# A change to a kernel

A Trainium2 kernel in Tile. Each change is traced through the code before it is run; then its result is given, and at the end why.

## The inputs

From the reference program:

~~~python
D_MODEL = 2048
BATCH = 1
SEQ = 512
DEPTH = 1
N_MIXERS = 3
GRID_W = 64
BRANCH_W = D_MODEL
NORM_EPS = 1e-6
POOL_WINDOWS = (2, 4, 8, 16)
N_POOL_GROUPS = 4
POOL_GROUP_DIM = BRANCH_W // N_POOL_GROUPS
GLA_HEADS = 4
GLA_KEY_W = D_MODEL // 2
GLA_VAL_W = BRANCH_W
GLA_DK = GLA_KEY_W // GLA_HEADS
GLA_DV = GLA_VAL_W // GLA_HEADS
GLA_LOWRANK = 16
GLA_TAU = 16.0
GLA_CHUNK = 64
ATTN_HEAD_DIM = 128
ATTN_HEADS = BRANCH_W // ATTN_HEAD_DIM
ATTN_KV_HEADS = 4
ATTN_GROUP = ATTN_HEADS // ATTN_KV_HEADS
ATTN_Q_W = ATTN_HEADS * ATTN_HEAD_DIM
ATTN_KV_W = ATTN_KV_HEADS * ATTN_HEAD_DIM
ATTN_BLOCK = 128
ROPE_AXIS_DIM = ATTN_HEAD_DIM // 2
ROPE_THETA = 10000.0
HEAD_DIM = 64
A_Q_HEADS = 12
A_KV_HEADS = 4
A_GROUP = A_Q_HEADS // A_KV_HEADS
WINDOW = 128
BLOCK = 128
B_HEADS = 12
C_HEADS = 4
C_HEAD_DIM = 128
MEM_TOKENS = 256
N_BRANCHES = 3
A_WIDTH = A_Q_HEADS * HEAD_DIM
A_KV_WIDTH = A_KV_HEADS * HEAD_DIM
B_WIDTH = B_HEADS * HEAD_DIM
C_WIDTH = C_HEADS * C_HEAD_DIM
def setup_inputs(seed=0):
    out = dict(first_inputs(seed))
    for name, value in second_inputs(seed + 1).items():
        if name != "x":
            out[name + "_2"] = value
    return out
def setup_inputs(seed=0):
    import zlib
    import numpy as np
    out = dict(_drawn_inputs(seed))
    spreads = {}
    factors = {'b_mod': 4.053,
     'pool_scale': 2.941,
     'norm_gain_2': 8.0,
     'mem_norm_gain_2': 8.0,
     'q_gain_a_2': 8.0,
     'k_gain_a_2': 8.0,
     'sinks_a_2': 200.0,
     'q_gain_b_2': 8.0,
     'k_gain_b_2': 8.0,
     'q_gain_c_2': 8.0,
     'k_gain_c_2': 8.0}
    for name, (base, spread) in spreads.items():
        noise = np.random.default_rng([zlib.crc32(name.encode()), seed]).standard_normal(out[name].shape)
        drawn = base * np.exp(spread * noise) if base else spread * noise
        out[name] = __import__('jax').numpy.asarray(drawn.astype(out[name].dtype))
    for name, factor in factors.items():
        out[name] = (out[name] * factor).astype(out[name].dtype)
    return out
~~~

## The kernel

This version passes the check below. Parts that the changes do not touch are left out, as marked.

~~~python
import numpy as np
from contextlib import ExitStack
import concourse.bass as bass
import concourse.tile as tile
from concourse import mybir
F32 = mybir.dt.float32
F32R = mybir.dt.float32r
AF = mybir.ActivationFunctionType
ALU = mybir.AluOpType
AX = mybir.AxisListType
PSUM = bass.MemoryType.PSUM
P = 128
D = 2048
T = 512
NT = T // P
NK = D // P
MEM = 256
EPS = 1e-6
NEG = -1e30
POOL_WINDOWS = (2, 4, 8, 16)
SLOPES = [float(v) for v in np.exp2(np.float32(-8.0) * np.arange(1, 13, dtype=np.float32) / np.float32(12))]
R_BMOD, R_C, R_PS, R_NG, R_MG, R_QA, R_KA, R_QB, R_KB, R_QC, R_KC = 0, 48, 64, 80, 96, 112, 113, 114, 115, 116, 117
NROWS = 118
QA, KA, VA, ZA, QB, KB, VB, ZB, FB, GL = 0, 768, 1024, 1280, 2048, 2816, 3584, 4352, 5120, 6156
class Stream:
    def __init__(self, nc, plan, raw, hl, bufs, ahead):
        self.nc, self.plan, self.hlp = nc, plan, hl
        self.raw, self.bufs, self.out = raw, bufs, 0
        self.ahead = ahead
        self.nd = self.ns = 0
        self.raws, self.ready, self.queue = {}, [], []
        self.gemv = None
        self.more, self.made = None, 0
    def lend(self, pool):
        self.more, self.ahead = pool, self.ahead + 2
    def give_back(self):
        self.more, self.ahead = None, self.ahead - 2
    def _dma(self):
        pool, w, row0, kc, n, segs, key = self.plan[self.nd]
        raw = self.raw.tile([P, 1024], F32, tag="raw", name="raw")
        v = raw[:, : kc * n].rearrange("p (j n) -> p j n", n=n)
        for c0, m, d0 in segs:
            src = w[row0 : row0 + kc * P, c0 : c0 + m].rearrange("(j p) n -> p j n", p=P)
            self.nc.sync.dma_start(v[:, :, d0 : d0 + m], src)
        self.raws[self.nd] = v
        self.out += 1
        self.nd += 1
    def pump(self):
        while self.nd < len(self.plan) and self.out < self.bufs:
            self._dma()
    def _piece(self):
# ... lines 52 to 64 left out
        if key is None:
            kc, n = v.shape[1], v.shape[2]
            hlp = self.more if self.more is not None and self.made % 6 > 3 else self.hlp
            self.made += 1
            hi = hlp.tile([P, 512], F32R, tag="whi", name="whi")
            lo = hlp.tile([P, 512], F32R, tag="wlo", name="wlo")
# ... lines 71 to 81 left out
    def whole(self):
        self.pump()
        self.ns += 1
        return self.raws.pop(self.ns - 1)
    def done(self):
        self.out -= 1
        self.pump()
    def fill(self, n):
        while len(self.ready) < n and self._piece():
            pass
    def take(self, n=1):
        self.fill(n + self.ahead)
        r, self.ready = self.ready[:n], self.ready[n:]
        return r
def build(tc, nc, x, vecs, bgate, fg, sinks, bforget, w_mod, w_pin, w_grp, w_pout, mem, w_in, w_kv,
          w_ba, w_bb, w_bc, w_out, ident, tri, dmask, rel, csel, edge, out):
    es = ExitStack()
    with es:
        _build(es, tc, nc, x, vecs, bgate, fg, sinks, bforget, w_mod, w_pin, w_grp, w_pout, mem, w_in, w_kv,
               w_ba, w_bb, w_bc, w_out, ident, tri, dmask, rel, csel, edge, out)
def _build(es, tc, nc, x, vecs, bgate, fg, sinks, bforget, w_mod, w_pin, w_grp, w_pout, mem, w_in, w_kv,
           w_ba, w_bb, w_bc, w_out, ident, tri, dmask, rel, csel, edge, out):
    V, S, PE = nc.vector, nc.scalar, nc.tensor
    mult, add, sub, vmax, vmin = ALU.mult, ALU.add, ALU.subtract, ALU.max, ALU.min
    def r32(ap):
        return ap.bitcast(F32)
    plan = []
    def ent(w, kp, segs, n=512, kc=2, pool="S", key=None, row0=None):
        plan.append((pool, w, kp * kc * P if row0 is None else row0, kc, n, segs, key))
    for kp in range(8):
        for c in range(2):
            ent(w_kv, kp, [(512 * c, 512, 0)])
    for kp in range(8):
        ent(w_pin, kp, [(0, 512, 0)])
        ent(w_pin, kp, [(512, 384, 0)], n=384)
    shifts = [(k, c) for k in range(NK) for c in range(2)]
    def plan_shift(n):
        for k, c in shifts[:n]:
            ent(w_mod, 0, [(1024 * c, 1024, 0)], n=1024, kc=1, row0=k * P, key=("s", c, k))
        del shifts[:n]
    for r in range(2):
        ent(w_pin, 0, [(896, 128, 0)], n=128, kc=8, row0=1024 * r)
    plan_shift(2)
    GRP = {2: {2: (0, 0), 5: (0, 1)}, 3: {2: (1, 0), 5: (1, 1)}, 4: {3: (2, 0), 6: (2, 1)}, 5: {3: (3, 0), 6: (3, 1)}}
    def plan_group(w, segs, n=512, grp={}, gate=None, shift=0):
        for kp in range(8):
            if gate is not None:
                ent(w_mod, kp, [(4096 + 512 * gate, 512, 0)], key=("g", gate, kp))
            ent(w, kp, segs, n=n)
            plan_shift(shift)
            if kp in grp:
                ent(w_grp, 0, [(0, 512, 0)], row0=512 * grp[kp][0] + 256 * grp[kp][1])
    for g in range(2, 8):
        plan_group(w_pin, [(512 * g, 512, 0)], grp=GRP.get(g, {}), shift=2)
    for cg in range(4):
        plan_group(w_pout, [(512 * cg, 512, 0)], gate=cg)
    CG = [(5120, 346), (5466, 346), (5812, 344)]
    for c0, n in CG:
        plan_group(w_in, [(c0, n, 0)], n=n)
    for a in range(2):
        plan_group(w_in, [(QA + 384 * a, 384, 0), (KA + 128 * a, 128, 384)])
        plan_group(w_in, [(VA + 128 * a, 128, 0), (ZA + 384 * a, 384, 128)])
    for b in range(3):
        plan_group(w_in, [(QB + 256 * b, 256, 0), (KB + 256 * b, 256, 256)])
        plan_group(w_in, [(VB + 256 * b, 256, 0), (ZB + 256 * b, 256, 256)])
    BR = [(w_ba, 0, 3), (w_bb, 6, 3), (w_bc, 12, 2)]
    def plan_branch(cg, i):
        w, _, npair = BR[i]
        for kp in range(npair):
            ent(w, kp, [(512 * cg, 512, 0)])
    for cg in range(4):
        for i in range(3):
            plan_group(w_in, [(GL + 2048 * i + 512 * cg, 512, 0)])
        for i in range(3):
            plan_branch(cg, i)
    for cg in range(4):
        plan_group(w_out, [(512 * cg, 512, 0)])
    mod_plan = [("G", w_mod, j2 * 256, 2, 512, [(2048 + 512 * q, 512, 0)], ("h", q, j2)) for q in range(4) for j2 in range(8)]
    base = es.enter_context(tc.tile_pool(name="base", bufs=1))
    rawp = es.enter_context(tc.tile_pool(name="rawp", bufs=3))
    hlp = es.enter_context(tc.tile_pool(name="hlp", bufs=4))
    psp = es.enter_context(tc.tile_pool(name="psp", bufs=1, space=PSUM))
    drp = es.enter_context(tc.tile_pool(name="drp", bufs=1, space=bass.MemoryType.DRAM))
    xg_d = drp.tile([T, D], F32, name="xg_d")
    idf = base.tile([P, P], F32, name="idf")
    cols = base.tile([P, NROWS], F32, name="cols")
    gains = base.tile([P, 4], F32, name="gains")
    ones = base.tile([P, P], F32, name="ones")
    csil = base.tile([P, NK], F32, name="csil")
    r12 = base.tile([P, NT], F32, name="r12")
    r1 = base.tile([P, NT], F32, name="r1")
    st2 = base.tile([P, 2, 4, NT], F32, name="st2")
    def bank(tag, name=None):
        return psp.tile([P, 512], F32, tag=tag, name=name or tag)
# ... lines 176 to 178 left out
    def advance(lane=0):
        side = lanes[lane]
        while side:
            try:
                next(side[0][0])
                return
            except StopIteration:
                side.pop(0)
    def step():
        for lane, side in enumerate(lanes):
            if side:
                credit[lane] += side[0][1]
                while side and credit[lane] >= 1:
                    credit[lane] -= 1
                    advance(lane)
    def drain(lane=0):
        while lanes[lane]:
            advance(lane)
    def aside(gen, rate=1.0, lane=0):
        lanes[lane].append((gen, rate))
    def mm(ps, lhsT, rhs, start=False, stop=False):
        PE.matmul(ps, lhsT=lhsT, rhs=rhs, start=start, stop=stop)
    def mm3(ps, sh, sl, mh, ml, start, stop):
        mm(ps, sh, mh, start=start)
        mm(ps, sh, ml)
        mm(ps, sl, mh, stop=stop)
    def tile_steps(banks, k0, one, first, last, evac):
        if last:
            halves = st.take(2)
            hc = halves[0][0].shape[1]
            for b, ps in enumerate(banks):
                for i, (wh, wl) in enumerate(halves):
                    for j in range(hc):
                        one(ps, b, k0 + i * hc + j, wh[:, j, :], wl[:, j, :], first and i + j == 0, i == 1 and j == hc - 1)
                        if (j % 2 or j == hc - 1) and (i == 0 or j < hc - 1):
                            step()
                if evac is not None:
                    evac(b, ps)
                step()
        else:
            for i in range(2):
                ((wh, wl),) = st.take(1)
                hc = wh.shape[1]
                for b, ps in enumerate(banks):
                    for j in range(hc):
                        one(ps, b, k0 + i * hc + j, wh[:, j, :], wl[:, j, :], first and i + j == 0, False)
                    step()
    def chan_tile(banks, k0, ah, al, first, last, evac=None):
        def one(ps, b, k, wh, wl, start, stop):
            c = slice(b * P, (b + 1) * P)
            mm3(ps, wh[:, c], wl[:, c], ah[k], al[k], start, stop)
        tile_steps(banks, k0, one, first, last, evac)
    def tok_tile(banks, k0, ah, al, first, last, n=512, evac=None):
        def one(ps, b, k, wh, wl, start, stop):
            c = slice(b * P, (b + 1) * P)
            mm3(ps[:, :n], ah[k][:, c], al[k][:, c], wh[:, :n], wl[:, :n], start, stop)
        tile_steps(banks, k0, one, first, last, evac)
    def rsqrt(pool, y, ss, inv, n):
        a = pool.tile([P, n], F32, tag="rs_a", name="rs_a", bufs=2)
        t = pool.tile([P, n], F32, tag="rs_t", name="rs_t", bufs=2)
        V.tensor_scalar(out=a, in0=ss, scalar1=inv, scalar2=EPS, op0=mult, op1=add)
        S.activation(t, a, AF.Sqrt)
        V.reciprocal(y, t)
        V.tensor_tensor(out=t, in0=y, in1=y, op=mult)
        V.tensor_tensor(out=t, in0=t, in1=a, op=mult)
        V.tensor_scalar(out=t, in0=t, scalar1=-0.5, scalar2=1.5, op0=mult, op1=add)
        V.tensor_tensor(out=y, in0=y, in1=t, op=mult)
    M4 = ["m0", "m1", "m2", "m3"]
    S4 = ["s0", "s1", "s2", "s3"]
    kvp = ExitStack()
    kvpool = kvp.enter_context(tc.tile_pool(name="kvp", bufs=1))
    mkv = kvpool.tile([P, 2, 1024], F32, name="mkv")
    yhs = ExitStack()
    yhp = yhs.enter_context(tc.tile_pool(name="yhp", bufs=1))
    xq = [yhp.tile([P, 4, T], F32, tag=f"yh{q}", name=f"xq{q}") for q in range(4)]
    xnT = [xq[k // 4][:, k % 4, :] for k in range(NK)]
    st.lend(yhs.enter_context(tc.tile_pool(name="hlx", bufs=2)))
    p0 = ExitStack()
    a0 = p0.enter_context(tc.tile_pool(name="a0", bufs=1))
    mod = Stream(nc, mod_plan, p0.enter_context(tc.tile_pool(name="gp", bufs=9)), None, 9, 0)
    rows = a0.tile([P, P], F32, name="rows")
    def nat(w, i, q, tag):
        t = base.tile([P, T], F32, tag=tag, name="nat")
        nc.sync.dma_start(t, w[i * P : (i + 1) * P, q * T : (q + 1) * T])
        return t
# ... lines 264 to 267 left out
    for q in range(1, 4):
        for i in range(2):
            mems[i].append(nat(mem, i, q, f"h_h{4 * i + q}"))
    V.memset(ones, 1.0)
    b = bank("s3")
    PE.transpose(b[:, :NROWS], rows[:NROWS, :], idf[:NROWS, :NROWS])
    V.tensor_copy(cols, b[:, :NROWS])
    nb = [0]
    def next_bank():
        nb[0] += 1
        return bank(S4[nb[0] % 3])
    memt = []
    def mem_pair(cp):
        b = next_bank()
        m = a0.tile([P, 2, MEM], F32, tag="memt", name="memt", bufs=4)
        for c in range(2):
            k = 2 * cp + c
            for i in range(2):
                PE.transpose(b[:, c * MEM + i * P : c * MEM + (i + 1) * P], mems[i][k // 4][:, (k % 4) * P : (k % 4 + 1) * P], idf)
        for c in range(2):
            k = 2 * cp + c
            S.activation(m[:, c, :], b[:, c * MEM : (c + 1) * MEM], AF.Copy, scale=cols[:, R_MG + k : R_MG + k + 1])
            memt.append(m[:, c, :])
    mem_pair(0)
    S.activation(csil, cols[:, R_C : R_C + NK], AF.Silu)
    bsc1 = a0.tile([P, NK], F32, name="bsc1")
    V.tensor_scalar(out=bsc1, in0=cols[:, R_BMOD + 16 : R_BMOD + 32], scalar1=1.0, scalar2=None, op0=add)
    for i, (r, d) in enumerate(((R_QA, 64), (R_QB, 64), (R_QC, 128))):
        V.tensor_scalar(out=gains[:, i : i + 1], in0=cols[:, r : r + 1], scalar1=float(np.float32(d) ** np.float32(-0.5)),
                        scalar2=None, op0=mult)
    mem_pair(1)
    ssq = a0.tile([P, 6, 4], F32, name="ssq")
    ssx = a0.tile([P, 6], F32, name="ssx")
    rx = a0.tile([P, 6], F32, name="rx")
    xts = [[] for _ in range(NT)]
    def squares(ts, i):
        for q, t in enumerate(ts):
            junk = a0.tile([P, T], F32, tag="junk", name="junk")
            S.activation(junk, t, AF.Square, accum_out=ssq[:, i, q : q + 1])
            if q % 2:
                yield
    def x_prep():
        for tt in range(NT + 1):
            if tt < NT:
                yield from squares(xts[tt], tt)
                V.tensor_reduce(out=ssx[:, tt : tt + 1], in_=ssq[:, tt, :], axis=AX.X, op=add)
                rsqrt(a0, rx[:, tt : tt + 1], ssx[:, tt : tt + 1], 1.0 / D, 1)
                yield
# ... lines 316 to 325 left out
    def mem_scales():
        for i in range(2):
            yield from squares(mems[i], 4 + i)
        V.tensor_reduce(out=ssx[:, 4:6], in_=ssq[:, 4:6, :], axis=AX.X, op=add)
        rsqrt(a0, rx[:, 4:6], ssx[:, 4:6], 1.0 / D, 2)
    h_h, h_l = [], []
    colb = bank("s3", "colb")
    accs = {}
    more = {}
    def gemv(key, v):
        kind, g, j2 = key
        if kind != "h":
            more[kind](g, j2, v)
            return
        if j2 == 0:
            accs[g] = [a0.tile([P, 512], F32, tag=f"acc{e}", name="acc", bufs=2) for e in range(2)]
        for e in range(2):
            k = 2 * j2 + e
            acc, w = accs[g][e], csil[:, k : k + 1]
            if j2 == 0:
                V.tensor_scalar(out=acc, in0=v[:, e, :], scalar1=w, scalar2=None, op0=mult)
            else:
                V.scalar_tensor_tensor(out=acc, in0=v[:, e, :], scalar=w, in1=acc, op0=mult, op1=add)
    def col_sums(g):
        for q in range(4):
            for e in range(2):
                mm(colb[:, 4 * g + q : 4 * g + q + 1], accs[g][e][:, q * P : (q + 1) * P], ones[:, 0:1], start=e == 0, stop=e == 1)
    def make_xs(k):
        scl = a0.tile([P, 1], F32, tag="scl", name="scl", bufs=4)
        V.tensor_tensor(out=scl, in0=colb[:, k : k + 1], in1=bsc1[:, k : k + 1], op=add)
        S.activation(xnT[k], xnT[k], AF.Copy, scale=scl)
        S.copy(h_h[k], xnT[k])
# ... lines 358 to 379 left out
    def ev_mem(c):
        def ev(i, ps):
            V.tensor_scalar(out=mkv[:, i, c * 512 : (c + 1) * 512], in0=ps, scalar1=rx[:, 4 + i : 5 + i], scalar2=None, op0=mult)
        return ev
    def pace(rate):
        lanes[1][0] = (lanes[1][0][0], rate)
    for kp in range(8):
        if kp < 6:
            mem_pair(kp + 2)
        for c in range(2):
# ... lines 390 to 400 left out
            if i == 12:
                drain()
                pace(0.8)
                h_h.extend(base.tile([P, T], F32R, tag=f"h_h{k}", name=f"h_h{k}") for k in range(NK))
                h_l.extend(base.tile([P, T], F32R, tag=f"h_l{k}", name=f"h_l{k}") for k in range(NK))
# ... lines 406 to 413 left out
    mod.bufs = 9
    ub = [bank(t) for t in M4]
    u1 = [bank(t) for t in S4[:3]]
    for kp in range(8):
# ... lines 418 to 426 left out
    yp = ys.enter_context(tc.tile_pool(name="yp", bufs=1))
    yr = [yp.tile([P, T], F32, tag=f"yl{k}", name=f"yr{k}") for k in range(NK)]
    y_h, y_l = [None] * NK, [None] * NK
    p1 = ExitStack()
    a1 = p1.enter_context(tc.tile_pool(name="a1", bufs=1))
    ups = [a1.tile([P, 4, 528], F32, name=f"up{i}") for i in range(2)]
    edg = a1.tile([P, 4, 2, 8], F32, name="edg")
# ... lines 434 to 437 left out
    def evac_u(g):
        def ev(b, ps):
            S.copy(ups[g % 2][:, b, 8:520], ps)
        return ev
    def pooled(i, cp, ph, pl):
# ... lines 443 to 445 left out
        while span < w:
            n = T + w - 2 * span
            t = a1.tile([P, 2, 528], F32, tag=f"tr{span % 3}", name="tr", bufs=1)
            V.tensor_tensor(out=t[:, :, :n], in0=src[:, :, s0 : s0 + n], in1=src[:, :, s0 + span : s0 + span + n], op=add)
            src, s0 = t, 0
            span *= 2
# ... lines 452 to 454 left out
        V.tensor_tensor(out=src[:, :, :hw], in0=src[:, :, :hw], in1=e0, op=mult)
# ... lines 456 to 458 left out
        praw = a1.tile([P, 2, T], F32, tag="praw", name="praw")
        V.scalar_tensor_tensor(out=praw, in0=src[:, :, :T], scalar=1.0 / w, in1=up[:, :, 8:520], op0=mult, op1=sub)
# ... lines 461 to 463 left out
        V.tensor_tensor(out=pl, in0=praw, in1=r32(ph), op=sub)
        yield
    grp_banks = {}
    def new_pool(i, cp):
        ph = a1.tile([P, 2, T], F32R, tag="ph", name="ph")
        pl = a1.tile([P, 2, T], F32R, tag="pl", name="pl")
        aside(pooled(i, cp, ph, pl), 0.5)
        return [ph[:, c, :] for c in range(2)], [pl[:, c, :] for c in range(2)]
    def grp_tile(i, cp, pool):
        drain()
        if cp == 0:
            grp_banks[i] = [bank(t) for t in S4]
        chan_tile(grp_banks[i], 0, pool[0], pool[1], cp == 0, cp == 1)
    def grp_out(i):
        for ct in range(4):
            k = 4 * i + ct
            S.activation(yr[k], grp_banks[i][ct], AF.Copy, scale=cols[:, R_PS + k : R_PS + k + 1])
            yield
    def evac_g(g):
        yh = yhp.tile([P, 4, T], F32R, tag=f"yh{g}", name=f"y_h{g}")
        sgs = []
        def ev(b, ps):
            if b % 2 == 0:
                two = a1.tile([P, 2, T], F32, tag=f"sacc{b // 2}", name="sg")
                sgs.extend((two[:, 0, :], two[:, 1, :]))
            S.activation(sgs[b], ps, AF.Silu)
            if b == 3:
                aside(y_out(), 0.3)
        def y_out():
            for b in range(5):
# ... lines 494 to 497 left out
                if b:
                    y_l[k - 1] = yp.tile([P, T], F32R, tag=f"yl{k - 1}", name=f"y_l{k - 1}")
# ... lines 500 to 505 left out
    pool = [None]
    def pool_loop(evac, grp={}, before=None):
        banks = [bank(t) for t in M4]
        for kp in range(8):
            if before is not None:
                before(kp)
            chan_tile(banks, 2 * kp, h_h, h_l, kp == 0, kp == 7, evac=evac)
            if kp in grp:
                i, cp = grp[kp]
                grp_tile(i, cp, pool[0])
                if cp:
                    aside(grp_out(i), 0.5)
                if (i, cp) != (3, 1):
                    pool[0] = new_pool(i + cp, 1 - cp)
    sacc = [a1.tile([P, 1024], F32, tag=f"sacc{c}", name=f"sacc{c}") for c in range(2)]
    def shift_part(c, k, v):
        w, v = csil[:, k : k + 1], v[:, 0, :]
        if k == 0:
            V.tensor_scalar(out=sacc[c], in0=v, scalar1=w, scalar2=None, op0=mult)
        else:
            V.scalar_tensor_tensor(out=sacc[c], in0=v, scalar=w, in1=sacc[c], op0=mult, op1=add)
    more["s"] = shift_part
    shf = a1.tile([P, NK], F32, name="shf")
    shifted = [0]
    def add_shift():
        for k in range(NK + 1):
            if k < NK:
                S.activation(xnT[k], xnT[k], AF.Identity, bias=shf[:, k : k + 1])
                S.copy(h_h[k], xnT[k])
            if k:
                V.tensor_tensor(out=h_l[k - 1], in0=xnT[k - 1], in1=r32(h_h[k - 1]), op=sub)
                shifted[0] += 1
            yield
    gacc = {}
    def gate_part(cg, kp, v):
        if kp == 0:
            gacc[cg] = yp.tile([P, 512], F32, tag="gacc", name="gacc", bufs=2)
        for j in range(2):
            k = 2 * kp + j
            if k == 0:
                V.tensor_scalar(out=gacc[cg], in0=v[:, j, :], scalar1=csil[:, k : k + 1], scalar2=None, op0=mult)
            else:
                V.scalar_tensor_tensor(out=gacc[cg], in0=v[:, j, :], scalar=csil[:, k : k + 1], in1=gacc[cg], op0=mult, op1=add)
    more["g"] = gate_part
    for b in range(4):
        evac_u(0)(b, ub[b])
# ... lines 552 to 557 left out
    def begin_shift(kp):
        if kp < 7:
            return
        drain()
        sb = bank("s3", "shb")
        for k in range(NK):
            mm(sb[:, k : k + 1], sacc[k // 8][:, (k % 8) * P : (k % 8 + 1) * P], ones[:, 0:1], start=True, stop=True)
        V.tensor_tensor(out=shf, in0=sb[:, 0:NK], in1=cols[:, R_BMOD : R_BMOD + NK], op=add)
        aside(add_shift(), 0.5, 1)
    pool_loop(evac_u(2), grp=GRP[2])
    def after_shift(kp):
        while shifted[0] <= 2 * kp + 1:
            advance(1)
    pool_loop(evac_u(3), grp=GRP[3], before=begin_shift)
    pool_loop(evac_g(0), grp=GRP[4], before=after_shift)
    for g in range(1, 4):
        pool_loop(evac_g(g), grp=GRP.get(4 + g, {}))
    pob = [bank(t) for t in M4]
    for kp in range(6):
# ... lines 577 to 580 left out
    a2 = p2.enter_context(tc.tile_pool(name="a2", bufs=1))
    fgr = a2.tile([P, D], F32, name="fgr")
    nc.sync.dma_start(fgr, fg.partition_broadcast(P))
    bgr = a2.tile([P, D], F32, name="bgr")
    nc.sync.dma_start(bgr, bgate.partition_broadcast(P))
    def new_x(cg, ts, xrs, xgs):
        for tt in range(NT + 1):
            if tt < NT:
                V.tensor_tensor(out=xrs[tt], in0=ts[tt], in1=xrs[tt], op=add)
                xgs.append(a2.tile([P, 512], F32, tag=f"xg{tt}", name="xg"))
                V.tensor_tensor(out=xgs[tt], in0=xrs[tt], in1=fgr[:, cg * 512 : (cg + 1) * 512], op=mult)
            if tt:
                S.activation(ts[tt - 1], xrs[tt - 1], AF.Square, accum_out=st2[:, 0, cg, tt - 1 : tt])
                S.activation(ts[tt - 1], xgs[tt - 1], AF.Square, accum_out=st2[:, 1, cg, tt - 1 : tt])
            yield
# ... lines 596 to 607 left out
        for tt in range(NT):
            nc.sync.dma_start(xg_d[tt * P : (tt + 1) * P, cg * 512 : (cg + 1) * 512], xgs[tt])
    def row_scales():
        ssum = a2.tile([P, 2, NT], F32, name="ssum")
        for q in range(2):
            V.tensor_tensor(out=ssum[:, q, :], in0=st2[:, q, 0, :], in1=st2[:, q, 1, :], op=add)
            for cg in (2, 3):
                V.tensor_tensor(out=ssum[:, q, :], in0=ssum[:, q, :], in1=st2[:, q, cg, :], op=add)
        rsqrt(a2, r1, ssum[:, 0, :], 1.0 / D, NT)
        V.tensor_tensor(out=ssum[:, 1, :], in0=ssum[:, 1, :], in1=r1, op=mult)
        V.tensor_tensor(out=ssum[:, 1, :], in0=ssum[:, 1, :], in1=r1, op=mult)
        rsqrt(a2, r12, ssum[:, 1, :], 1.0 / D, NT)
        V.tensor_tensor(out=r12, in0=r12, in1=r1, op=mult)
        yield
    for cg in range(4):
# ... lines 623 to 625 left out
        grow = a2.tile([P, 512], F32, tag="grow", name="grow", bufs=2)
        ts = []
        def ev(tt, ps, cg=cg, grow=grow, ts=ts, xrs=xrs, xgs=xgs):
            t = a2.tile([P, 512], F32, tag=f"t{tt}", name="t")
            V.tensor_tensor(out=t, in0=ps, in1=grow, op=mult)
            ts.append(t)
            if tt == NT - 1:
                aside(new_x(cg, ts, xrs, xgs), 0.3)
        for kp in range(0 if cg else 6, 8):
            if cg == 3 and kp == 4:
                st.give_back()
            if kp == 6:
                drain()
                for tt in range(NT):
                    xr = a2.tile([P, 512], F32, tag=f"xr{tt}", name="xr")
                    nc.sync.dma_start(xr, x[tt * P : (tt + 1) * P, cg * 512 : (cg + 1) * 512])
                    xrs.append(xr)
            if kp == 7:
                gp = bank("s3", "gps")
                mm(gp, ones, gacc[cg], start=True, stop=True)
                V.tensor_tensor(out=grow, in0=gp, in1=bgr[:, cg * 512 : (cg + 1) * 512], op=add)
            tok_tile(banks, 2 * kp, y_h, y_l, kp == 0, kp == 7, evac=ev)
        aside(transp_hn(cg, xgs), 0.3)
    aside(row_scales(), 0.25)
    c0, n0 = CG[0]
    cb = [bank(t) for t in M4]
    for kp in range(6):
# ... lines 653 to 658 left out
    uraw_p = us.enter_context(tc.tile_pool(name="uraw", bufs=1))
    ur = [uraw_p.tile([P, T], F32, tag=f"ur{k}", name=f"ur{k}") for k in range(NK)]
    p3 = ExitStack()
    a3 = p3.enter_context(tc.tile_pool(name="a3", bufs=1))
    idr = a3.tile([P, P], F32R, name="idr")
    S.copy(idr, idf)
    dmf = a3.tile([P, P], F32, name="dmf")
    nc.sync.dma_start(dmf, dmask)
    dmr = a3.tile([P, P], F32R, name="dmr")
    S.copy(dmr, dmf)
    rels = a3.tile([P, 256], F32, name="rels")
    nc.sync.dma_start(rels, rel)
    csl = a3.tile([P, 12], F32, name="csl")
    nc.sync.dma_start(csl, csel)
    snk = a3.tile([P, 12], F32, name="snk")
    nc.sync.dma_start(snk, sinks.partition_broadcast(P))
    bfg = a3.tile([P, 12], F32, name="bfg")
    nc.sync.dma_start(bfg, bforget.partition_broadcast(P))
    def new_qk():
        return a3.tile([P, NT, 524], F32, tag="qk", name="qk")
    def new_vz():
        return a3.tile([P, NT, 512], F32, tag="vz", name="vz")
    def scaled(i, dst, src, tt):
        if i % 2:
            S.activation(dst, src, AF.Copy, scale=r12[:, tt : tt + 1])
        else:
            V.tensor_scalar(out=dst, in0=src, scalar1=r12[:, tt : tt + 1], scalar2=None, op0=mult)
    def head_norm(t, c0, nh, d, k0=None, kdup=None, beside=()):
        w = nh * d
        nt = t.shape[1]
        ss = a3.tile([P, nt, nh], F32, tag="hss", name="hss", bufs=2)
        rr = a3.tile([P, nt, nh], F32, tag="hrr", name="hrr", bufs=2)
        for tt in range(nt):
            sq = a3.tile([P, 512], F32, tag="sq", name="sq")
            S.activation(sq[:, :w], t[:, tt, c0 : c0 + w], AF.Square)
            V.tensor_reduce(out=ss[:, tt, :], in_=sq[:, :w].rearrange("p (h d) -> p h d", d=d), axis=AX.X, op=add)
            next(beside, None) if beside else None
            yield
# ... lines 697 to 699 left out
        for tt in range(nt):
# ... lines 701 to 710 left out
    def transp_split(srcs, hi, lo, gain):
        b = bank(S4[2 + nside[0] % 2])
        nside[0] += 1
        for i, s in enumerate(srcs):
            PE.transpose(b[:, i * P : (i + 1) * P], s, idf)
        n = len(srcs) * P
        S.activation(hi, b[:, :n], AF.Copy, scale=gain)
        V.scalar_tensor_tensor(out=lo, in0=b[:, :n], scalar=gain, in1=r32(hi), op0=mult, op1=sub)
    def transp_stack(srcs, outs, gain, keys):
# ... lines 720 to 723 left out
        for e in range(2):
            r, o = slice(64 * e, 64 * e + 64), slice(64 - 64 * e, 128 - 64 * e)
            hi = outs[e][0]
            S.activation(hi[r, :], b[r, :], AF.Copy, scale=gain[r, :])
            if keys:
                S.activation(hi[o, :], b[r, :], AF.Copy, scale=gain[r, :])
            for w in ((r, o) if keys else (o,)):
                V.scalar_tensor_tensor(out=outs[e][1][w, :], in0=b[r, :], scalar=gain[r, :], in1=r32(hi[r, :]), op0=mult, op1=sub)
        yield
    qk12 = a3.tile([P, 12, T], F32R, name="qk12")
    qkh, qkl = qk12[:, 0:6, :], qk12[:, 6:12, :]
    vhl = a3.tile([P, 2048], F32R, name="vhl")
    mov = a3.tile([P, T], F32R, name="mov")
    ct2 = a3.tile([P, T], F32R, name="ct2")
    def forget(qk):
        lf = a3.tile([P, 512], F32, tag="pt", name="lf", bufs=2).rearrange("p (t h) -> p t h", t=NT)
        trs = a3.tile([P, T], F32, tag="sq", name="trs")
        nc.sync.dma_start(trs, tri)
        V.memset(lf, 0.0)
        xl = a3.tile([P, NT, 12], F32, name="xl")
        el = a3.tile([P, NT, 12], F32, name="el")
        V.tensor_tensor(out=xl, in0=qk[:, :, 0:12], in1=bfg.unsqueeze(1).to_broadcast([P, NT, 12]), op=add)
        S.activation(el, xl, AF.Abs)
        S.activation(el, el, AF.Exp, scale=-1.0)
        wl = a3.tile([P, NT, 12], F32, name="wl")
        fl = a3.tile([P, NT, 12], F32, name="fl")
        V.tensor_scalar(out=wl, in0=el, scalar1=1.0, scalar2=None, op0=add)
        V.scalar_tensor_tensor(out=fl, in0=wl, scalar=-1.0, in1=el, op0=add, op1=sub)
        S.activation(el, wl, AF.Ln)
        yield
        yield
        V.reciprocal(wl, wl)
        V.tensor_tensor(out=fl, in0=fl, in1=wl, op=mult)
        V.tensor_tensor(out=el, in0=el, in1=fl, op=sub)
        V.scalar_tensor_tensor(out=lf[:, :, 0:12], in0=xl, scalar=0.0, in1=el, op0=vmin, op1=sub)
# ... lines 759 to 764 left out
        for tt in range(NT):
# ... lines 766 to 770 left out
        V.tensor_tensor(out=mov[32:64, :], in0=b[32:64, :], in1=r32(mov[32:64, :]), op=sub)
        S.copy(ct2[64:128, :], b[64:128, :])
        V.tensor_tensor(out=ct2[96:128, :], in0=b[96:128, :], in1=r32(ct2[96:128, :]), op=sub)
        yield
    def split_v(srcs, dst, d):
        for i, s in enumerate(srcs):
            dv = dst[i]
            S.copy(dv[:, :, :d], s)
            V.tensor_tensor(out=dv[:, :, d:], in0=s, in1=r32(dv[:, :, :d]), op=sub)
            yield
    def attend(kind, unit, qk, vz):
        d = 128 if kind == "C" else 64
        nh = {"A": 6, "B": 4, "C": 4}[kind]
        h0 = unit * nh
        def silu_z():
            z = vz[:, :, zoff : zoff + nh * d]
            S.activation(z, z, AF.Silu)
        hs = {}
        def head_state(h):
            if h not in hs:
                s = {}
                s["nm"] = a3.tile([P, NT], F32, tag="nm", name="nm", bufs=3)
                s["den"] = a3.tile([P, NT], F32, tag="den", name="den", bufs=3)
                if kind == "B" and "cs" not in s:
                    s["cs"] = a3.tile([P, T], F32R, tag="cst", name="cst", bufs=2)
                    S.activation(s["cs"], r32(ct2), AF.Copy, scale=csl[:, h0 + h : h0 + h + 1])
                hs[h] = s
            return hs[h]
# ... lines 799 to 831 left out
        parts = {"A": [[(0, 0, 128), (1, 128, 256)], [(2, 0, 256), (3, 256, 256)]],
                 "B": [[(0, 0, 128), (1, 128, 256)], [(2, 0, 384)], [(3, 0, 512)]],
                 "C": [[(0, 0, 256), (1, 256, 256)], [(2, 0, 256), (3, 256, 256)]]}[kind]
        items = [(h, segs) for h in range(nh) for segs in parts]
        its = {}
        def release(h):
            s = hs[h]
            if kind == "C":
                os_[0] = a3.tile([P, T], F32, tag="os", name="os")
                S.copy(os_[0], s["o"])
                return
            if h % 2 == 0:
                os_[0] = a3.tile([P, T], F32, tag="os", name="os")
            here, there = slice(64 * (h % 2), 64 * (h % 2) + 64), slice(64 - 64 * (h % 2), 128 - 64 * (h % 2))
            S.copy(os_[0][here, :], s["o"][there, :])
            V.tensor_tensor(out=os_[0][here, :], in0=s["o"][here, :], in1=os_[0][here, :], op=add)
        def finish(h):
            s = hs.pop(h)
            if kind == "A":
                se = a3.tile([P, NT], F32, tag="se", name="se", bufs=2)
                S.activation(se, s["nm"], AF.Exp, bias=snk[:, h0 + h : h0 + h + 1])
                V.tensor_tensor(out=s["den"], in0=s["den"], in1=se, op=add)
            V.reciprocal(s["den"], s["den"])
            if kind == "C" or h % 2 == 0:
                un_[0] = a3.tile([P, NT, P], F32, tag="un", name="un")
            u = un_[0] if kind == "C" else un_[0][:, :, 64 * (h % 2) : 64 * (h % 2) + 64]
            V.tensor_tensor(out=u, in0=z[:, :, h * d : (h + 1) * d], in1=s["den"].unsqueeze(2).to_broadcast([P, NT, d]), op=mult)
            if kind == "C":
                pend.append([un_[0], 12 + h, 0, os_[0]])
            elif h % 2:
                pend.append([un_[0], {"A": 3 * unit, "B": 6 + 2 * unit}[kind] + h // 2, 0, os_[0]])
        def s0(e):
            h, segs = items[e]
            s = head_state(h)
            b = bank(S4[e % 2])
            if kind == "A":
                kh, kl = qk12[:, 6 + 2 * (h // 3), :], qk12[:, 7 + 2 * (h // 3), :]
            elif kind == "B":
                kh, kl = qk12[:, 4 + h, :], qk12[:, 8 + h, :]
            for qt, c0, n in segs:
                qs, bb = slice(qt * P, (qt + 1) * P), b[:, c0 : c0 + n]
                k0 = max(qt - 1, 0) * P if kind == "A" else 0
                ks = slice(k0, k0 + n)
                if kind == "C":
                    mm3(bb, qkh[:, h, qs], qkl[:, h, qs], kch[:, h, ks], kcl[:, h, ks], True, True)
                else:
                    mm(bb, qk12[:, h, qs], kh[:, ks], start=True)
                    mm(bb, qk12[:, h, qs], kl[:, ks], stop=kind != "B")
                if kind == "B":
                    mm(bb, s["cs"][:, qs], mov[:, :n])
                    mm(b[:, c0 + n - P : c0 + n], idr, dmr, stop=True)
            if segs[0][0] == 0 and h + 1 < nh:
                head_state(h + 1)
            pt = a3.tile([P, 512], F32, tag="pt", name="pt", bufs=2)
            its[e] = pt
            q0, nq = segs[0][0], len(segs)
            same = all(g[2] == segs[0][2] for g in segs)
            groups = [(q0, nq, 0, segs[0][2])] if same else [(qt, 1, c0, n) for qt, c0, n in segs]
            for qt, m, c0, n in groups:
                v = b[:, c0 : c0 + m * n].rearrange("p (m n) -> p m n", n=n)
                if kind == "A":
                    w = pt[:, c0 : c0 + m * n].rearrange("p (m n) -> p m n", n=n)
                    V.scalar_tensor_tensor(out=w, in0=rels[:, 256 - n :].unsqueeze(1).to_broadcast([P, m, n]), scalar=SLOPES[h0 + h],
                                           in1=v, op0=mult, op1=add)
                    V.tensor_reduce(out=s["nm"][:, qt : qt + m], in_=w, axis=AX.X, op=vmax)
                else:
                    V.tensor_reduce(out=s["nm"][:, qt : qt + m], in_=v, axis=AX.X, op=vmax, negate=True)
            if kind == "A":
                nm = s["nm"][:, q0 : q0 + nq]
                V.tensor_scalar(out=nm, in0=nm, scalar1=snk[:, h0 + h : h0 + h + 1], scalar2=-1.0, op0=vmax, op1=mult)
            for qt, c0, n in segs:
                S.activation(pt[:, c0 : c0 + n], (pt if kind == "A" else b)[:, c0 : c0 + n], AF.Exp, bias=s["nm"][:, qt : qt + 1],
                             accum_out=s["den"][:, qt : qt + 1])
# ... lines 905 to 908 left out
        def s2(e):
            h, segs = items[e]
            pt = its.pop(e)
            b = bank("s2")
            s = hs[h]
            if segs[0][0] == 0:
                s["ph"] = a3.tile([P, 1280], F32R, tag="pth", name="pth")
                s["pl"] = a3.tile([P, 1280], F32R, tag="ptl", name="ptl")
            blocks = sorted((k, qt, c0 + i * P) for qt, c0, n in segs for i in range(n // P)
                            for k in [i + (max(qt - 1, 0) if kind == "A" else 0)])
            runs = []
            for x, (k, qt, c) in enumerate(blocks):
                PE.transpose(b[:, x * P : (x + 1) * P], pt[:, c : c + P], idf)
                to = off[k] + (qt - first(k)) * P
                if runs and runs[-1][1] + runs[-1][2] * P == to:
                    runs[-1][2] += 1
                else:
                    runs.append([x, to, 1])
            todo = []
            while runs:
                x, to, m = runs.pop(0)
                reg = 1
                step_ = runs[0][1] - to if runs else 0
                while runs and runs[0][2] == m and runs[0][1] == to + reg * step_ and kind == "C":
                    runs.pop(0)
                    reg += 1
                todo.append((x, to, m, reg, step_))
            for x, to, m, reg, st_ in todo:
                src = b[:, x * P : (x + m * reg) * P]
                for i, t in enumerate((s["ph"], s["pl"])):
                    if reg > 1:
                        dst = t[:, : reg * st_].rearrange("p (r c) -> p r c", r=reg)[:, :, to : to + m * P]
                        sv = src.rearrange("p (r c) -> p r c", r=reg)
                        hv = s["ph"][:, : reg * st_].rearrange("p (r c) -> p r c", r=reg)[:, :, to : to + m * P]
                    else:
                        dst, sv, hv = t[:, to : to + m * P], src, s["ph"][:, to : to + m * P]
                    if i == 0:
                        S.copy(dst, sv)
                    else:
                        V.tensor_tensor(out=dst, in0=sv, in1=r32(hv), op=sub)
        def s4(e):
            h, segs = items[e]
            if segs[-1][0] != NT - 1:
                return
            s = hs[h]
            o = s["o"] = bank("s3")
            order = (0, 2, 1, 3) if kind == "A" else range(nk)
            for x, k in enumerate(order):
                q0 = first(k) * P
                ob = o[:, q0 : q0 + wide(k) * P]
                ph, pl = s["ph"][:, off[k] : off[k + 1]], s["pl"][:, off[k] : off[k + 1]]
                st_, sp_ = x == 0, x == nk - 1
                if kind == "C":
                    mm3(ob, vv[:, k, h, :128], vv[:, k, h, 128:], ph, pl, st_, sp_)
                else:
                    v = vv[:, k, h // 3 if kind == "A" else h, :]
                    mm(ob, v, ph, start=st_)
                    mm(ob, v, pl, stop=sp_)
            later.append(h)
        un_, os_ = [None], [None]
        pend, later = [], []
        def flush(e, force=False):
            for q in pend:
                q[2] += 1
            if pend and (force or pend[0][2] > 1):
                un, chunk, _, os = pend.pop(0)
                b = bank(S4[(e + 1) % 2])
                for tt in range(NT):
                    PE.transpose(b[:, tt * P : (tt + 1) * P], un[:, tt, :], idf)
                V.tensor_tensor(out=ur[chunk], in0=b, in1=os, op=mult)
        ne = len(items)
        for e in range(ne + 2):
            for h in later:
                release(h)
            if e < ne:
                s0(e)
            while later:
                finish(later.pop(0))
            yield
            if e >= 2:
                s4(e - 2)
            flush(e)
            if 1 <= e <= ne:
                s2(e - 1)
            yield
# ... lines 994 to 997 left out
        yield
        while pend:
            flush(0, True)
            yield
    kch = qkh[:, 4:6, :].rearrange("p a (b t) -> p (a b) t", t=MEM)
    kcl = qkl[:, 4:6, :].rearrange("p a (b t) -> p (a b) t", t=MEM)
    def mem_keys():
        yield from head_norm(mkv, 0, 4, 128)
        for h in range(4):
            transp_split([mkv[:, m, h * P : (h + 1) * P] for m in range(2)], kch[:, h, :], kcl[:, h, :], cols[:, R_KC : R_KC + 1])
            yield
    qk, vz = new_qk(), new_vz()
    def ev0(tt, ps):
        scaled(tt, qk[:, tt, 0:346], ps[:, :346], tt)
    def ev1(tt, ps):
        scaled(tt, qk[:, tt, 346:524], ps[:, :178], tt)
        scaled(tt + 1, vz[:, tt, 0:168], ps[:, 178:346], tt)
    def ev2(tt, ps):
        scaled(tt, vz[:, tt, 168:512], ps[:, :344], tt)
    rrow = mkv[:, 0, :T]
    def r_row():
        dg = a3.tile([P, 512], F32, tag="pt", name="dg", bufs=2)
        for tt in range(NT):
            V.tensor_scalar(out=dg[:, tt * P : (tt + 1) * P], in0=idf, scalar1=r12[:, tt : tt + 1], scalar2=None, op0=mult)
        yield
        yield
        b = bank("s1")
        mm(b, ones, dg, start=True, stop=True)
        S.copy(rrow, b)
        yield
    def proj(dst, last):
        banks = [bank(t) for t in M4]
        def ev(tt, ps):
            scaled(tt, dst[:, tt, 0:512], ps, tt)
        for kp in range(8):
            if last and kp == 7:
                drain()
            tok_tile(banks, 2 * kp, h_h, h_l, kp == 0, kp == 7, evac=ev)
    aside(mem_keys(), 0.2)
    for kp in (6, 7):
        tok_tile(cb, 2 * kp, h_h, h_l, False, kp == 7, n=n0, evac=ev0)
    aside(forget(qk), 0.3)
    aside(r_row(), 0.35)
    for (c0, n), ev in zip(CG[1:], (ev1, ev2)):
        cb = [bank(t) for t in M4]
        for kp in range(8):
            tok_tile(cb, 2 * kp, h_h, h_l, kp == 0, kp == 7, n=n, evac=ev)
    drain()
    aside(attend("C", 0, qk, vz), 0.34)
    for kind, unit in (("A", 0), ("A", 1), ("B", 0), ("B", 1), ("B", 2)):
        qk2 = new_qk()
        proj(qk2, False)
        vz2 = new_vz()
        proj(vz2, True)
        aside(attend(kind, unit, qk2, vz2), 0.4)
    p4 = ExitStack()
    u_h, u_l = [], []
    def split_u():
        for k in list(range(12, 16)) + list(range(12)):
            S.copy(u_h[k], ur[k])
            V.tensor_tensor(out=u_l[k], in0=ur[k], in1=r32(u_h[k]), op=sub)
            yield
# ... lines 1060 to 1062 left out
    def set_banks():
        nbk[0] += 1
        return [bank(t) for t in (S4 if nbk[0] > 2 and nbk[0] % 2 else M4)]
    def new_g(i, ct):
        if i == 1:
            return a4.tile([P, T], F32, tag=f"g{ct}", name="g")
        return uraw_p.tile([P, T], F32, tag=f"gx{ct}" if i == 0 else f"ur{12 + ct}", name="g")
    def logits(cg, i):
        nonlocal a4
        banks = set_banks()
        def ev(ct, ps):
            g = new_g(i, ct)
            gt[i, ct] = g
            V.tensor_tensor(out=g, in0=ps, in1=rrow, op=mult)
            S.activation(g, g, AF.Sigmoid)
        for kp in range(8):
            if cg == 0 and i == 1 and kp == 7:
                drain()
                p3.close()
                a4 = p4.enter_context(tc.tile_pool(name="a4", bufs=1))
                u_h.extend(a4.tile([P, T], F32R, name=f"u_h{k}") for k in range(NK))
                u_l.extend(a4.tile([P, T], F32R, name=f"u_l{k}") for k in range(NK))
                aside(split_u(), 0.4)
            chan_tile(banks, 2 * kp, h_h, h_l, kp == 0, kp == 7, evac=ev)
    def branch(cg, i):
        banks = set_banks()
        _, k0, npair = BR[i]
        def ev(ct, ps):
            g = gt[i, ct]
            if i == 0:
                y = g if cg == 3 else uraw_p.tile([P, T], F32, tag=f"ur{4 * cg + ct}", name="yraw")
                V.tensor_tensor(out=y, in0=ps, in1=g, op=mult)
                yt[4 * cg + ct] = y
            else:
                y = yt[4 * cg + ct]
                V.tensor_tensor(out=g, in0=ps, in1=g, op=mult)
                V.tensor_tensor(out=y, in0=y, in1=g, op=add)
        for kp in range(npair):
            chan_tile(banks, k0 + 2 * kp, u_h, u_l, kp == 0, kp == npair - 1, evac=ev)
    def split_ys(ks):
        for k in ks:
            S.copy(h_h[k], yt[k])
            V.tensor_tensor(out=h_l[k], in0=yt[k], in1=r32(h_h[k]), op=sub)
            yield
# ... lines 1107 to 1121 left out
        for tt in range(NT):
# ... lines 1123 to 1125 left out
        def ev(tt, ps, cg=cg, xs=xs):
            V.scalar_tensor_tensor(out=xs[tt], in0=xs[tt], scalar=r1[:, tt : tt + 1], in1=ps, op0=mult, op1=add)
            nc.sync.dma_start(out[tt * P : (tt + 1) * P, cg * 512 : (cg + 1) * 512], xs[tt])
        for kp in range(8):
# ... lines 1130 to 1138 left out
    two = lambda n: np.concatenate([v(n), v(n)])
# ... lines 1140 to 1167 left out
def kernel(**inputs):
    import concourse.bacc as bacc
    from concourse.bass_utils import run_bass_kernel_spmd
    nc = bacc.Bacc("TRN2", target_bir_lowering=False, num_devices=1, dynamic_dma_scratch_size=1024)
    arrays = {k: np.ascontiguousarray(a) for k, a in host_arrays(inputs).items()}
    aps = {k: nc.dram_tensor(k, a.shape, mybir.dt.from_np(a.dtype), kind="ExternalInput").ap() for k, a in arrays.items()}
    o = nc.dram_tensor("out_0_dram", (T, D), F32, kind="ExternalOutput").ap()
    with tile.TileContext(nc) as tc:
        with tc.manual_schedule():
            build(tc, nc, out=o, **aps)
    r = run_bass_kernel_spmd(nc, [arrays], core_ids=[0])
    return r.results[0]["out_0_dram"].reshape(1, T, D)
~~~

## The check

Each version is built for the chip and then run in the instruction-level simulator with its race detector on. The run must end, and the outputs must be finite and agree with the reference within bounds. A version can fail by a data race, a semaphore race, a deadlock, NaN or inf, wrong values, a read of memory that it has not written, or a refusal by the build. The simulator fills memory that was never written with NaN and refuses most reads of bytes that still belong to an earlier tile. Tile gives a tile its slot at its first write; tiles of one tag take their slots in the order in which the code first writes them, while other ready work may be reordered; a deadlock over slots is found when the kernel is built.

## Change 1, to the kernel above

~~~diff
--- before.py
+++ after.py
@@ -111,28 +111,29 @@
     for kp in range(8):
         for c in range(2):
             ent(w_kv, kp, [(512 * c, 512, 0)])
-    for kp in range(8):
-        ent(w_pin, kp, [(0, 512, 0)])
-        ent(w_pin, kp, [(512, 384, 0)], n=384)
     shifts = [(k, c) for k in range(NK) for c in range(2)]
     def plan_shift(n):
         for k, c in shifts[:n]:
             ent(w_mod, 0, [(1024 * c, 1024, 0)], n=1024, kc=1, row0=k * P, key=("s", c, k))
         del shifts[:n]
+    for kp in range(8):
+        ent(w_pin, kp, [(0, 512, 0)])
+        ent(w_pin, kp, [(512, 384, 0)], n=384)
+        plan_shift((0, 0, 1, 1, 2, 2, 2, 2)[kp])
     for r in range(2):
         ent(w_pin, 0, [(896, 128, 0)], n=128, kc=8, row0=1024 * r)
-    plan_shift(2)
+        plan_shift(1)
     GRP = {2: {2: (0, 0), 5: (0, 1)}, 3: {2: (1, 0), 5: (1, 1)}, 4: {3: (2, 0), 6: (2, 1)}, 5: {3: (3, 0), 6: (3, 1)}}
-    def plan_group(w, segs, n=512, grp={}, gate=None, shift=0):
+    def plan_group(w, segs, n=512, grp={}, gate=None, shift=None):
         for kp in range(8):
             if gate is not None:
                 ent(w_mod, kp, [(4096 + 512 * gate, 512, 0)], key=("g", gate, kp))
             ent(w, kp, segs, n=n)
-            plan_shift(shift)
+            plan_shift(shift[kp] if shift else 0)
             if kp in grp:
                 ent(w_grp, 0, [(0, 512, 0)], row0=512 * grp[kp][0] + 256 * grp[kp][1])
     for g in range(2, 8):
-        plan_group(w_pin, [(512 * g, 512, 0)], grp=GRP.get(g, {}), shift=2)
+        plan_group(w_pin, [(512 * g, 512, 0)], grp=GRP.get(g, {}), shift={2: (2, 1, 1, 1, 2, 1, 1, 1), 3: (2, 1, 2, 1, 2, 1, 1, 0)}.get(g))
     for cg in range(4):
         plan_group(w_pout, [(512 * cg, 512, 0)], gate=cg)
     CG = [(5120, 346), (5466, 346), (5812, 344)]
@@ -253,6 +254,13 @@
     xq = [yhp.tile([P, 4, T], F32, tag=f"yh{q}", name=f"xq{q}") for q in range(4)]
     xnT = [xq[k // 4][:, k % 4, :] for k in range(NK)]
     st.lend(yhs.enter_context(tc.tile_pool(name="hlx", bufs=2)))
+    sacc = [yhp.tile([P, 1024], F32, tag=f"sacc{c}", name=f"sacc{c}") for c in range(2)]
+    def shift_part(c, k, v):
+        w, v = csil[:, k : k + 1], v[:, 0, :]
+        if k == 0:
+            V.tensor_scalar(out=sacc[c], in0=v, scalar1=w, scalar2=None, op0=mult)
+        else:
+            V.scalar_tensor_tensor(out=sacc[c], in0=v, scalar=w, in1=sacc[c], op0=mult, op1=add)
     p0 = ExitStack()
     a0 = p0.enter_context(tc.tile_pool(name="a0", bufs=1))
     mod = Stream(nc, mod_plan, p0.enter_context(tc.tile_pool(name="gp", bufs=9)), None, 9, 0)
@@ -331,7 +339,7 @@
     h_h, h_l = [], []
     colb = bank("s3", "colb")
     accs = {}
-    more = {}
+    more = {"s": shift_part}
     def gemv(key, v):
         kind, g, j2 = key
         if kind != "h":
@@ -484,7 +492,7 @@
         sgs = []
         def ev(b, ps):
             if b % 2 == 0:
-                two = a1.tile([P, 2, T], F32, tag=f"sacc{b // 2}", name="sg")
+                two = yhp.tile([P, 2, T], F32, tag=f"sacc{b // 2}", name="sg")
                 sgs.extend((two[:, 0, :], two[:, 1, :]))
             S.activation(sgs[b], ps, AF.Silu)
             if b == 3:
@@ -517,14 +525,6 @@
                     aside(grp_out(i), 0.5)
                 if (i, cp) != (3, 1):
                     pool[0] = new_pool(i + cp, 1 - cp)
-    sacc = [a1.tile([P, 1024], F32, tag=f"sacc{c}", name=f"sacc{c}") for c in range(2)]
-    def shift_part(c, k, v):
-        w, v = csil[:, k : k + 1], v[:, 0, :]
-        if k == 0:
-            V.tensor_scalar(out=sacc[c], in0=v, scalar1=w, scalar2=None, op0=mult)
-        else:
-            V.scalar_tensor_tensor(out=sacc[c], in0=v, scalar=w, in1=sacc[c], op0=mult, op1=add)
-    more["s"] = shift_part
     shf = a1.tile([P, NK], F32, name="shf")
     shifted = [0]
     def add_shift():
@@ -637,7 +637,9 @@
             if kp == 6:
                 drain()
                 for tt in range(NT):
-                    xr = a2.tile([P, 512], F32, tag=f"xr{tt}", name="xr")
+                    if tt % 2 == 0:
+                        two = yhp.tile([P, 2, T], F32, tag=f"sacc{tt // 2}", name="xr")
+                    xr = two[:, tt % 2, :]
                     nc.sync.dma_start(xr, x[tt * P : (tt + 1) * P, cg * 512 : (cg + 1) * 512])
                     xrs.append(xr)
             if kp == 7:
@@ -729,7 +731,8 @@
                 S.activation(hi[o, :], b[r, :], AF.Copy, scale=gain[r, :])
             for w in ((r, o) if keys else (o,)):
                 V.scalar_tensor_tensor(out=outs[e][1][w, :], in0=b[r, :], scalar=gain[r, :], in1=r32(hi[r, :]), op0=mult, op1=sub)
-        yield
+            if e or keys:
+                yield
     qk12 = a3.tile([P, 12, T], F32R, name="qk12")
     qkh, qkl = qk12[:, 0:6, :], qk12[:, 6:12, :]
     vhl = a3.tile([P, 2048], F32R, name="vhl")
@@ -785,6 +788,8 @@
         def silu_z():
             z = vz[:, :, zoff : zoff + nh * d]
             S.activation(z, z, AF.Silu)
+            t = a3.tile([P, 1], F32, tag="tab", name="tab", bufs=2)
+            S.activation(t, ones[:, 0:1], AF.Exp)
         hs = {}
         def head_state(h):
             if h not in hs:
@@ -970,7 +975,7 @@
         def flush(e, force=False):
             for q in pend:
                 q[2] += 1
-            if pend and (force or pend[0][2] > 1):
+            if pend and (force or pend[0][2] > 0):
                 un, chunk, _, os = pend.pop(0)
                 b = bank(S4[(e + 1) % 2])
                 for tt in range(NT):
@@ -982,12 +987,12 @@
                 release(h)
             if e < ne:
                 s0(e)
+            flush(e)
             while later:
                 finish(later.pop(0))
             yield
             if e >= 2:
                 s4(e - 2)
-            flush(e)
             if 1 <= e <= ne:
                 s2(e - 1)
             yield
@@ -1049,7 +1054,7 @@
         proj(qk2, False)
         vz2 = new_vz()
         proj(vz2, True)
-        aside(attend(kind, unit, qk2, vz2), 0.4)
+        aside(attend(kind, unit, qk2, vz2), 0.41)
     p4 = ExitStack()
     u_h, u_l = [], []
     def split_u():
~~~

### Trace

1. Hunks in order.
 a. Plan: "s" entries of `w_mod` move earlier, by tuples; `plan_group`'s `shift` becomes a tuple or None.
 b. `sacc` and `shift_part` move up; `sacc` goes from `a1` to `yhp`, tags `sacc0`, `sacc1`.
 c. `more = {"s": shift_part}`.
 d. `evac_g`'s `two` tiles come from `yhp`, same tags.
 e. The old `sacc` block is removed.
 f. `xr` becomes halves of `yhp` tiles of tags `sacc0/1`, no longer four `a2` tags.
 g. `transp_stack` yields inside the `e` loop.
 h. `silu_z` adds a `[P, 1]` tile `tab` and an Exp.
 i. `flush` fires at count > 0 and moves to just after `s0(e)`; its bank is `S4[(e + 1) % 2]`.
 j. The attend rate becomes 0.41.

2. Does the plan still hold all 32 shift entries, in time? First loop: 0+0+1+1+2+2+2+2 = 10. The `r` loop adds 2, giving 12. g=2: 2+1+1+1+2+1+1+1 = 10, giving 22. g=3: 2+1+2+1+2+1+1+0 = 10, giving 32. Groups 4 to 7 get None, hence 0. The old plan gave 2+16+14, so its last two also came after kp 6 of g=3. `begin_shift` reads `sacc` at kp=7 of g=3. By then kp 6's last `take` has called `fill(n + self.ahead)`, and `lend` made `ahead` larger by 2, so it must pass the shift entry to reach kp 7's pieces. The order stays (k, c), so k=0 writes each `sacc[c]` first. Complete and in time.

3. Are the names ready for the earlier entries? The first "s" entry now follows kp=2 of the u loop. `csil` is written by `S.activation(csil, ..., AF.Silu)` in the mem phase, before that. `more` holds "s" from its creation. `v` is `[P, 1, 1024]`, and `v[:, 0, :]` fits `sacc` `[P, 1024]`. Where `st.gemv` is assigned lies in omitted lines, as does `_piece`; the printed lines show nothing against it. Operands are SBUF fp32 on VectorE, legal.

4. Can an earlier shift op form a slot cycle? It uses one `raw` slot, bounded by `while ... self.out < self.bufs`. `hi`/`lo` allocations are unchanged in number ahead of PE. The VectorE op waits only on work traced earlier. No wait points forward in the trace.

5. Tags `sacc0/1` with one buffer. Trips: `sacc` (first write at k=0), then `sg` for g=0..3, then `xr` for cg=0..3. `sacc`'s last read is the matmul loop in `begin_shift`, g=3, ahead of `evac_g(0)`. For `sg` to `xr`: at cg=0, kp=6, `drain()` precedes the tile and DMA, so `y_out` from g=3 is already traced. For cg=1: `new_x(0)` is queued at the kp=7 evacuation, and the next xr DMAs come at kp=6 of cg=1, again after `drain()`. `transp_hn` is partly omitted; its printed lines use `xgs`. Each slot change follows the last access.

6. The `xr` halves: tt=0 creates the tile of tag `sacc0`, tt=1 writes its other half; tt=2 and 3 use `sacc1`. Each half is `[P, 512]`, written whole by its DMA before `V.tensor_tensor(out=xrs[tt], ...)`. `two` is assigned at every even tt, and `evac_g`'s `two` is local to its `ev`. Closed.

7. Space. In the a1 and a2 phases 8192 B move from one open pool to another: no change. The a0 phase grows by 8192 B. Bytes per partition: base 67,328; rawp 12,288; hlp 16,384; mkv 8,192; yhp 32,768; hlx 8,192; a0 about 19,400; gp 36,864. That is about 201,400, so about 209,600 now, against 224 KiB = 229,376 less the scratch, which the builder sets with `dynamic_dma_scratch_size=1024`. The a1 phase of the passing code, by the same count, is 145,152 + yp 36,864 + a1 46,144 = 228,160, so the limit is at least that. a0 fits.

8. Does `tab` fit? Two slots of 32 B add 64 B to `a3`. Printed tiles: 104,192 (base, rawp, hlp, mkv) + uraw 40,960 + a3 about 82,816 = 227,968; with `tab` 228,032. That is below the 228,160 that already builds. Omitted lines of `head_norm` and `forget` could hold more tiles, so the sum is not closed; on printed lines it fits.

9. `tab`'s operands: ScalarE reads `ones[:, 0:1]`, written by `V.memset(ones, 1.0)`, and writes SBUF. Nothing reads the result, exp(1) is finite, and two slots rotate over six attends. Harmless.

10. `transp_stack`: with `keys`, the bank is now held over a yield between e=0 and e=1. Could another tile take its tag meanwhile? Its allocation is in omitted lines. Lane 0 runs one generator at a time; main code between yields uses `M4` in `proj`, and `set_banks` uses `M4` for its first two calls, with `drain()` in `logits` at kp=7 of i=1. Printed callers cannot intrude.

11. The extra yields delay reads of `qk`, whose tag has one buffer, and `proj(qk2, False)` does not drain. Steps per proj: 7 × 8, then one before the first evacuation, so 57; times 0.41 gives about 23 advances before `qk2`'s first write. A later read of the old `qk` could be a slot deadlock. `head_norm` has 4 yields plus its omitted part, perhaps 4; for B, four stacks give at most 6. The last stack's transposes precede its yields, so the delay is about one advance for B and none for A. About 14 of 23 are used, and the rate rose. The omitted callers keep this from being exact, yet room appears.

12. `flush` timing, kind C (two items per head, ne=8). At e=3 `s4(1)` sets `later=[0]`. At e=4: `release(0)` writes `os`, `s0(4)`, `flush(4)` with empty `pend`, then `finish(0)` appends. At e=5: `s0(5)`, and `flush(5)` raises the count to 1 and emits the transposes reading `un` and the multiply reading `os`; then `s4(3)`. At e=6 `release(1)` writes the next `os`, after that read, and `finish(1)` takes `un` later still. The old flush also emitted at e=5. For A and B a pair shares `os`, so gaps are wider. Last: `s4(7)` at e=9, then omitted lines and `flush(0, True)`.

13. The flush bank: at e=5 it takes `S4[0]`, last used by `s0(4)`, whose reductions and Exp reads are traced; `s0(6)` takes `S4[0]` after the multiply. `s2` uses `bank("s2")` and `s4` `"s3"`. The VectorE multiply has one PSUM input, `b`, which fits the Trainium skill's PSUM page rule of at most one. Engine order on each bank comes from tracked accesses. Sound.

14. Weighing: no fault follows from the printed lines. The riskiest new access is the `xr` DMA into the slot of `sg`, closed by `drain()` at `kp == 6`. Residual doubt: the `a3` space, the `qk` slot timing, and the unseen `gemv` assignment. The forecast is that the version passes.

Verdict before the run: it passes the check (chance of passing: 82 in 100).

### Result

The version passed the check. It also gave the right result on a Trainium2 chip.

## Why change 1 passed

A near version deadlocked:

~~~text
DeadlockException: Deadlock detected!
Tile raw_7039 (needed by I-7040, InstDMACopy from kernel.py::44) is waiting for a slot of tag 'raw' (without tag= or offset=, a tile's tag is its name) of pool 'rawp' (bufs=3); all of that tag's slots are held by raw_6870, raw_6923, raw_6992.
Tile os_7030 (needed by I-7031, InstTensorCopy from kernel.py::846) is waiting for a slot of tag 'os' (without tag= or offset=, a tile's tag is its name) of pool 'a3' (bufs=1); all of that tag's slots are held by os_6954.
If the tiles on a line above must be live at the same time, raise bufs= for their tag or give some of them another tag.
  line 1180, in kernel: with tile.TileContext(nc) as tc:
~~~

From that version to this one:

~~~diff
--- before.py
+++ after.py
@@ -976,5 +976,5 @@
             for q in pend:
                 q[2] += 1
-            if pend and (force or pend[0][2] > 1):
+            if pend and (force or pend[0][2] > 0):
                 un, chunk, _, os = pend.pop(0)
                 b = bank(S4[(e + 1) % 2])
~~~

The tightest spot is tag `os`: one slot in pool `a3`, rewritten by `release` at the top of a trip, while its reader, the multiply in `flush`, is traced elsewhere. Change 1 moves `flush(e)` ahead of `finish`, so a newly appended entry no longer gets a count in its own trip.

Kind C: `finish(0)` appends at e=4. At e=5 the count becomes 1; `pend[0][2] > 0` emits `V.tensor_tensor(out=ur[chunk], in0=b, in1=os, op=mult)`. At e=6 `release(1)` takes a new `os`, its old holder already read. The old order counted at e=4 and e=5, so `> 1` also emitted at e=5; threshold and placement belong together.

The near version has the new placement with `> 1`. It emits at e=6, after `release(1)` has asked for the slot. The first write of the new `os` waits for a read that the code writes later. The message says so: `os_7030`, needed by a TensorCopy, waits while `os_6954` holds the only slot. Line 846 is the kind C copy in `release`: it is line 841 before change 1, which adds five lines above it. The stuck pair is likely not the one of e=6 but heads 2 and 3. `s0(6)`, traced with no yield after `release(1)`, has nine instructions, more than the seven ids between I-7031 and raw_7039. `finish(2)` appends at e=8, e=9 only raises the count to 1, and head 3 is released after the loop, in left-out lines, with a printed yield before the forced `flush`. With `> 0` head 2's multiply is emitted at e=9, ahead of that release. The `raw` line is likely a consequence: stalled work keeps the three raw slots unreleased. Two rules decide: a tile takes its slot at its first write, which comes from the check's text, and under `tc.manual_schedule()` each engine issues in the written order, so that an instruction that has to wait holds up everything written after it on its engine; the message fits both.

The trace in hindsight. The forecast was right. Step 12 decided it: emission at e=5, before `release(1)` at e=6, is the order that the near version breaks. One clause there is false: "For A and B a pair shares `os`, so gaps are wider". For A, `finish(1)` appends at e=6 and `release(2)` takes the next `os` at e=8: two trips, as in C (4 to 6). For B, with three items per head, they are e=8 and e=11, wider indeed. A is thus as tight as C, and the emission at e=7 keeps it right. Steps 8, 10 and 11 rested on left-out lines or a guess; step 3 left the `gemv` assignment open. The pass settles space, slots and that assignment for this build.

To carry over. When a delayed consumer is moved within a software-pipelined loop, recount by trip its emission against the next first write of each single-slot tile it reads, since the delay threshold and the call's place together set the trip of that emission.
